# A change to a kernel

A Trainium2 kernel in raw Bass. Each change is traced through the code before it is run; then its result is given, and at the end why.

## The inputs

From the reference program:

~~~python
D_MODEL = 1024
BATCH = 1
SEQ = 256
DEPTH = 2
HEAD_DIM = 64
EPS = 1e-6
A_HEADS = 8
A_PATTERNS = ((128, 1), (512, 4), (2048, 16))
B_Q_HEADS = 8
B_KV_HEADS = 2
B_GROUP = B_Q_HEADS // B_KV_HEADS
B_WINDOW = 128
ATTN_BLOCK = 128
ROPE_THETA = 500000.0
ROT_DIM = HEAD_DIM // 4
C_HEADS = 8
C_KEY_DIM = D_MODEL // C_HEADS
C_VAL_DIM = D_MODEL // C_HEADS
C_CHUNK = 64
D_FF = (7 * D_MODEL) // 2
N_EXPERTS = 8
TOP_K = 2
MOE_BLOCK = 128
N_EVEN = (DEPTH + 1) // 2
N_ODD = DEPTH // 2
A_WIDTH = A_HEADS * HEAD_DIM
B_Q_WIDTH = B_Q_HEADS * HEAD_DIM
B_KV_WIDTH = B_KV_HEADS * HEAD_DIM
IN_ATTN = 3 * A_WIDTH + B_Q_WIDTH + 2 * B_KV_WIDTH
MIX_ATTN = A_WIDTH + B_Q_WIDTH
C_K_WIDTH = C_HEADS * C_KEY_DIM
C_V_WIDTH = C_HEADS * C_VAL_DIM
IN_REC = 2 * C_K_WIDTH + 2 * C_V_WIDTH
kernel_name = "hybrid_dilated_swa_hgrn2_moe"
~~~

The reference program's inputs, by name, type and shape:

~~~text
x: float32 [1, 256, 1024]
positions: int32 [1, 256]
g_mix: float32 [2, 1024]
g_ffn: float32 [2, 1024]
g_final: float32 [1024]
w_in_attn: float32 [1, 1024, 2304]
w_out_attn: float32 [1, 1024, 1024]
attn_sinks: float32 [1, 8]
w_in_rec: float32 [1, 1024, 4096]
rec_lower_bounds: float32 [2, 1024]
rec_norm_g: float32 [1, 1024]
w_out_rec: float32 [1, 1024, 1024]
w_gate_dense: float32 [1, 1024, 3584]
w_up_dense: float32 [1, 1024, 3584]
w_down_dense: float32 [1, 3584, 1024]
w_router: float32 [1, 1024, 8]
w_gate_moe: float32 [1, 8, 1024, 3584]
w_up_moe: float32 [1, 8, 1024, 3584]
w_down_moe: float32 [1, 8, 3584, 1024]
~~~

## The kernel

This version passes the check below. Parts that the changes do not touch are left out, as marked.

~~~python
from contextlib import ExitStack
import numpy as np
import concourse.bass as bass
from concourse import mybir
ALU = mybir.AluOpType
ACT = mybir.ActivationFunctionType
AX = mybir.AxisListType
F32 = mybir.dt.float32
F32R = mybir.dt.float32r
I32 = mybir.dt.int32
U32 = mybir.dt.uint32
U8 = mybir.dt.uint8
P = 128
TT = 2
TOK = P * TT
D = 1024
KC = D // P
EPS = 1e-6
HD = 64
AH, BH, KVH = 8, 8, 2
WIN_A, WIN_B = 128, 127
ROT = 16
THETA = 500000.0
CH = 8
FF = 3584
NE = 8
CAP = 128
UNIT = 2048
BLK = 512
RAW = 7
SPL = 3
FB = FF // BLK
FCH = FF // P
FFN_UNITS = 4 * FB + FCH // 2
LEAD = RAW + SPL
AHEAD = 3
LEVELS = 7
BIG = 3.0e38
SCALE = HD ** -0.5
GATE, UP, TR, YB = 0, 2, 4, 6
TB = (4, 5, 2, 3)
OWN = (2, 3, 4, 7)
OB = (5, 6, 4, 7)
SB, PB, VB = (0, 1), 2, (4, 5)
QKT = (0, 1, 2, 3, 6, 7, 3)
OUT_A = ((3, 6), (7, 0))
FILLER = {0: (6, 0, 0, 4), 1: (6, 1, 0, 4), 2: (7, 0, 0, 4), 3: (7, 1, 0, 4), 4: (8, 0, 0, 4), 5: (8, 1, 0, 4),
          8: (9, 0, 0, 2), 9: (9, 1, 0, 2), 11: (9, 0, 2, 4), 12: (9, 1, 2, 4),
          13: (10, 0, 0, 2), 14: (10, 0, 2, 4), 16: (10, 1, 0, 2), 17: (10, 1, 2, 4)}
SPLIT_AT = {2: 10, 4: 11, 8: 12, 16: 13}
LAST = ((TR, TR + 1), (GATE, UP))
OUT_R = ((0, 1), (6, 7))
class Tally:
    def __init__(self):
        self.count, self.per, self.var = {}, {}, None
    def at(self, key, less=0):
        c = self.count.get(key, 0) - less
        p = self.per.get(key, 0)
        return c if self.var is None or not p else self.var * p + c
    def step(self, key, by=1):
        self.count[key] = self.count.get(key, 0) + by
        return self.at(key)
    def enter(self, var, per):
        self.var, self.per, self.start = var, per, dict(self.count)
    def leave(self, rounds):
        for k in set(self.count) | set(self.per):
            got = self.count.get(k, 0) - self.start.get(k, 0)
            assert got == self.per.get(k, 0), (k, got, self.per.get(k, 0))
        self.count, self.var = dict(self.start), rounds
def spread(ap, dim, n):
    shape = list(ap.shape)
    assert shape[dim] == 1
    shape[dim] = n
    return ap.broadcast_to(shape)
def col_blocks(w, c0, n):
    v = w.rearrange("(k p) f -> p k f", p=P)
    return [v[:, h * 4:h * 4 + 4, c0:c0 + n] for h in range(2)]
def build(nc, x, positions, g_mix, g_ffn, g_final, w_in_attn, w_out_attn, attn_sinks, w_in_rec,
# ... lines 79 to 81 left out
    with ctx:
        def sb(name, shape, dt=F32):
            return ctx.enter_context(nc.sbuf_tensor(name, shape, dt))
        def sem(name):
            return ctx.enter_context(nc.semaphore(name))
# ... lines 87 to 89 left out
        X = sb("X", [P, TT, D])
        U = sb("U", [P, TT, D])
# ... lines 92 to 115 left out
        ST = sb("ST", [P, TOK], F32R)
        mk = sb("mk", [P, 3, NE])
        att = sb("att", [P, 3, 16])
        rt = sb("rt", [P, 12, TT, 8])
        rti = sb("rti", [P, TT, 8], U32)
        cols = sb("cols", [P, TT, 2 * NE + 1])
        gates = sb("gates", [P, TT, 2 * NE])
        gl = sb("gl", [P, TT])
        ebase = sb("ebase", [P, 8])
        rowf = sb("rowf", [P, 4, TT, 8])
        row_f = sb("row_f", [P, 4, TT, 2])
        row_to = sb("row_to", [P, TT, 2], U32)
        row_from = sb("row_from", [P, TT, 2], U32)
        cnt = sb("cnt", [P, 4])
        nrounds = sb("nrounds", [P, 2], I32)
        bank = [ctx.enter_context(nc.psum_tensor(f"bank{i}", [P, BLK], F32)) for i in range(8)]
        def w_at(a, n):
            return work[:, a:a + n]
        NH = 2 * AH + BH + 2 * KVH + AH
        proj = w_at(0, TT * NH * HD).rearrange("p (t h d) -> p t h d", t=TT, h=NH)
        qkT = w_at(4608, 13 * TOK).rearrange("p (c n) -> p c n", c=13)
        sc = w_at(7936, 3 * 384).rearrange("p (s n) -> p s n", s=3)
        pT = w_at(9088, 2 * 384).rearrange("p (s n) -> p s n", s=2)
        rp = w_at(9856, 4 * TT * 26 * 8).rearrange("p (s t h d) -> p s t h d", s=4, t=TT, h=26)
        mi = w_at(4608, 3 * 384).bitcast(I32).rearrange("p (s n) -> p s n", s=3)
        mf = w_at(4608 + 1152, 5 * 384).rearrange("p (s n) -> p s n", s=5)
        biasA = w_at(11520, 384)
        biasB = w_at(11904, 384)
        rows = work[0:56, 12288:12288 + P]
        qT = w_at(0, 2048)
        kT = w_at(2048, 2048)
        fT = w_at(4096, 2048)
        aT = w_at(8192, 2048)
        aX = w_at(10240, 1024)
        V = w_at(11264, 2048).rearrange("p (t n) -> p t n", t=TT)
        sq = w_at(0, 2048).rearrange("p (s n) -> p s n", s=4)
        tot = [fT] + [w_at(6144 + 2048 - (4096 >> i), 2048 >> i) for i in range(1, LEVELS)]
        xr, xr2 = w_at(12416, P), w_at(12544, P)
        H = w_at(0, TT * FF).rearrange("p (t f) -> p t f", t=TT)
        xrow = w_at(3584, D)
# ... lines 156 to 158 left out
        S = w_at(8704, TOK).rearrange("p (t c) -> p t c", t=TT)
        SL = w_at(8960, TOK).rearrange("p (t c) -> p t c", t=TT)
# ... lines 161 to 163 left out
        sent = nc.dram_tensor("sent", [(2 * NE + 1) * CAP, D], F32).ap()
        done = nc.dram_tensor("done", [2 * NE * CAP, D], F32).ap()
        outb = w_at(0, TT * D).rearrange("p (t n) -> p t n", t=TT)
        def outputs_at(t_part, h_part, j):
            return t_part[:, j, :] if j >= AH // 2 else h_part[:, j // 2, j % 2 * TOK:(j % 2 + 1) * TOK]
        def proj_place(nb, t, src):
            first = (0, AH, 28, 2 * AH, 2 * AH + BH)[nb]
            if nb == 3:
                return (proj[:, t, first:first + 8, :].rearrange("p (j a) d -> p a j d", a=2),
                        src[:].rearrange("p (a j d) -> p a j d", a=2, j=4))
            h = 4 if nb == 4 else 8
            return proj[:, t, first:first + h, :], src[:, 0:h * HD].rearrange("p (h d) -> p h d", h=h)
# ... lines 176 to 180 left out
        hi_done, lo_done = sem("hi_done"), sem("lo_done")
        hi_half, lo_half = sem("hi_half"), sem("lo_half")
        unit_done = sem("unit_done")
        full = [sem(f"full{i}") for i in range(8)]
        free = [sem(f"free{i}") for i in range(8)]
        pool_seq, act_seq, dve_seq = sem("pool_seq"), sem("act_seq"), sem("dve_seq")
        consts = sem("consts")
        sq_done = sem("sq_done")
        rs_done = sem("rs_done")
        u_done = sem("u_done")
        sg_done = sem("sg_done")
        row_done = sem("row_done")
        th_done = sem("th_done")
        x_half, x_part = sem("x_half"), sem("x_part")
        rope_r, rope_s = sem("rope_r"), sem("rope_s")
        rope_m = sem("rope_m")
        lb_e = sem("lb_e")
        lb_d = sem("lb_d")
        roped = sem("roped")
        mx_ready, ex_ready = sem("mx_ready"), sem("ex_ready")
        p_ready, pv_done, oh_done = sem("p_ready"), sem("pv_done"), sem("oh_done")
        fg_done = sem("fg_done")
        qk_done = sem("qk_done")
        tot_done = sem("tot_done")
        qp_done, near_done = sem("qp_done"), sem("near_done")
        lev_done = sem("lev_done")
        kr_done = sem("kr_done")
        osq_done, oss_done, ostd_done = sem("osq_done"), sem("oss_done"), sem("ostd_done")
        hh_done = sem("hh_done")
        wr_hi_d, wr_split = sem("wr_hi_d"), sem("wr_split")
        rt_d, rt_e = sem("rt_d"), sem("rt_e")
        mask_done, rounds_in = sem("mask_done"), sem("rounds_in")
        mk_zero, gate_set = sem("mk_zero"), sem("gate_set")
        s_done = sem("s_done")
        last_done = sem("last_done")
        y_half, yh_done, part_sq, bias_set = sem("y_half"), sem("yh_done"), sem("part_sq"), sem("bias_set")
        zero_set, zeroed, shares_set = sem("zero_set"), sem("zeroed"), sem("shares_set")
# ... lines 218 to 242 left out
        FILLS = {GATE: 4, GATE + 1: 3 + 1, UP: 4, UP + 1: 3 + 1, TR: 4, TR + 1: 3, YB: 1, YB + 1: 1}
        FULLS = {GATE + 1: 1, UP + 1: 1, TR: 4, TR + 1: 3}
        ROUND = dict([(f"fill{b}", c) for b, c in FILLS.items()] + [(f"full{b}", c) for b, c in FULLS.items()],
                     unit=FFN_UNITS)
        def level_bank(i, hf):
            return 4 + (1 + 2 * i + hf) % 4
        Y_FREED = (13, 14)
        ZEROED = 2 * NE - 1 + NE + 1
# ... lines 251 to 277 left out
            def expert_unit(u, e):
                if u >= 4 * FB:
                    return dv[:, bass.ds(e, 1), u - 4 * FB]
                b, h = u // 4, u % 2
                return (gv, uv)[u % 4 // 2][:, bass.ds(e, 1), 4 * h:4 * h + 4, b * BLK:(b + 1) * BLK]
# ... lines 283 to 302 left out
        def _(pool):
            pool.memset(ident[:], 0.0).then_inc(pool_seq, 1)
            pool.memset(tri[:], 1.0).then_inc(pool_seq, 1)
            pool.memset(ones[:], 1.0).then_inc(consts, 1)
            pool.memset(epsc[:, 0:1], EPS).then_inc(consts, 1)
            pool.memset(epsc[:, 1:2], float(np.pi / 2)).then_inc(consts, 1)
            pool.wait_ge(pool_seq, 2)
            pool.affine_select(out=ident[:], in_=ident[:], compare_op=ALU.not_equal, fill=1.0, base=0,
                               pattern=[[-1, P]], channel_multiplier=1).then_inc(consts, 1)
            pool.affine_select(out=tri[:], in_=tri[:], compare_op=ALU.is_gt, fill=0.0, base=0,
                               pattern=[[1, P]], channel_multiplier=-1).then_inc(consts, 1)
            pool.iota(slots[:], pattern=[[1, P]], base=1, channel_multiplier=0,
                      allow_small_or_imprecise_dtypes=True).then_inc(consts, 1)
            pool.iota(iota8[:], pattern=[[1, 8]], base=0, channel_multiplier=0,
                      allow_small_or_imprecise_dtypes=True).then_inc(consts, 1)
            pool.iota(mi[:, 0, 0:P], pattern=[[-1, P]], base=0, channel_multiplier=1).then_inc(consts, 1)
            pool.iota(mi[:, 0, P:3 * P], pattern=[[-1, TOK]], base=P, channel_multiplier=1).then_inc(consts, 1)
            pool.iota(mi[:, 1, 0:P], pattern=[[0, P]], base=0, channel_multiplier=1).then_inc(consts, 1)
            pool.iota(mi[:, 1, P:2 * P], pattern=[[1, P]], base=0, channel_multiplier=0).then_inc(consts, 1)
            pool.iota(mi[:, 1, 2 * P:3 * P], pattern=[[1, P]], base=0, channel_multiplier=-1).then_inc(consts, 1)
            pool.memset(mk[:, 0, :], 0.0).then_inc(mk_zero, 1)
            pool.wait_ge(unit_done, 20)
            pool.memset(zeros, 0.0).then_inc(zero_set, 1)
            pool.wait_ge(zero_set, 1)
            for r in range(1, 2 * NE):
                pool.dma_start(sent[r * CAP:(r + 1) * CAP, :], zeros).then_inc(zeroed, 16)
            for r in range(NE - 1, 2 * NE):
                pool.dma_start(done[r * CAP:(r + 1) * CAP, :], zeros).then_inc(zeroed, 16)
            pool.wait_ge(zeroed, 16 * ZEROED)
            pool.dma_start(sent[2 * NE * CAP:, :], zeros).then_inc(y_stored, 16)
            for hf in range(2):
                pool.wait_ge(fg_done, 4 * (hf + 1))
                for lev in range(1, LEVELS):
                    w = 1024 >> (lev - 1)
                    below = tot[lev - 1][:, hf * w:(hf + 1) * w].rearrange("p (n two) -> p n two", two=2)
                    if lev > 1:
                        pool.wait_ge(tot_done, hf * (LEVELS - 1) + lev - 1)
                    pool.tensor_tensor(tot[lev][:, hf * w // 2:(hf + 1) * w // 2], below[:, :, 0],
                                       below[:, :, 1], ALU.mult).then_inc(tot_done, 1)
            for j in range(4):
# ... lines 343 to 358 left out
            seq = [2]
            def link(ins):
                ins.then_inc(pool_seq, 1)
                seq[0] += 1
                pool.wait_ge(pool_seq, seq[0])
# ... lines 364 to 422 left out
        def _(act):
            n = Tally()
            def link(ins):
                ins.then_inc(act_seq, 1)
                act.wait_ge(act_seq, n.step("seq"))
            def wait_full(b):
                n.step(f"fill{b}")
                act.wait_ge(full[b], n.step(f"full{b}"))
            def wait_units(k, *banks):
                saw_product(*banks)
                act.wait_ge(unit_done, unit_at(k))
            def unit_at(k):
                return k if n.var is None else n.var * FFN_UNITS + k
            def saw_product(*banks):
                for b in banks:
                    n.step(f"fill{b}")
            def drained(*banks):
                for b in banks:
                    act.wait_ge(free[b], n.at(f"fill{b}"))
            def saw(*banks):
                for b in banks:
                    n.step(f"fill{b}")
                    n.step(f"full{b}")
            def split_to(k):
                while n.count.get("u", 0) < k:
# ... lines 448 to 455 left out
                    for half, signal in ((slice(0, UNIT // 2), hi_half), (slice(UNIT // 2, UNIT), hi_done)):
                        if u == 1:
                            act.wait_ge(head_in if signal is hi_half else loaded[0], 16)
                        act.activation(w_hi[:, (u - 1) % SPL, half], raw[:, r, half], ACT.Copy).then_inc(signal, 1)
            act.dma_start(rows[0:16, :], g_mix.rearrange("l (k p) -> (l k) p", p=P)).then_inc(gain_in, 16)
            act.dma_start(rows[16:32, :], g_ffn.rearrange("l (k p) -> (l k) p", p=P)).then_inc(small_in, 16)
# ... lines 462 to 468 left out
            def rms(k):
                for t in range(TT):
                    link(act.activation(U[:, t, :], X[:, t, :], ACT.Square, accum_out=ss[:, k, t:t + 1]))
                act.activation(ss[:, k, 2:4], ss[:, k, 0:2], ACT.Sqrt, scale=1.0 / D,
                               bias=epsc[:, 0:1]).then_inc(sq_done, 1)
            def t_hi_part(gain, first=None, parts=range(4)):
                for j in parts:
                    if j == 2 and first is not None:
                        split_to(first + 1)
                    wait_full(TB[j])
                    for c in range(2):
                        k = 2 * j + c
                        act.activation(t_hi[:, k, :], bank[TB[j]][:, c * TOK:(c + 1) * TOK], ACT.Copy,
                                       scale=col[:, gain + k:gain + k + 1]).then_inc(th_done, 1)
            saw(6, 7)
            act.wait_ge(consts, 12)
            act.activation(epsc[:, 3:4], epsc[:, 0:1], ACT.Copy)
            act.wait_ge(free[6], 1)
            t_hi_part(0, first=0)
            split_to(SPL)
            act.wait_ge(x_in, 16 * TT)
            rms(0)
            act.wait_ge(lb_d, 1)
            act.activation(lbc[:, 1:3, :], lbc[:, 1:3, :], ACT.Exp).then_inc(lb_e, 1)
            act.wait_ge(rope_r, 1)
            act.activation(rope[:, 5, :, :], rope[:, 3, :, :], ACT.Sin).then_inc(rope_s, 1)
            act.activation(rope[:, 6, :, :], rope[:, 4, :, :], ACT.Sin, scale=-1.0,
                           bias=epsc[:, 1:2]).then_inc(rope_s, 1)
            act.wait_ge(wr_in, 16)
            act.activation(wr_hi, wr[:], ACT.Copy).then_inc(wr_hi_d, 1)
            def place(nb, b):
                to, src = proj_place(nb, 0, bank[b])
                act.activation(to, src, ACT.Copy, scale=ss[:, 0, 4:5]).then_inc(free[b], 1)
            def qk_copy(j):
                c = min(2, 13 - 2 * j)
                act.activation(qkT[:, 2 * j:2 * j + c, :],
                               bank[QKT[j]][:, 0:c * TOK].rearrange("p (c n) -> p c n", c=c),
                               ACT.Copy).then_inc(free[QKT[j]], 1)
            for nb in range(2):
                split_to(nb + 2 + SPL)
                saw_product(2 * nb + 1)
                wait_units(2 * nb + 2, 2 * nb)
                if nb == 0:
                    act.wait_ge(rs_done, 1)
                place(nb, 2 * nb)
            split_to(4 + SPL)
            for j in range(4):
                wait_full(QKT[j])
                if j % 2 == 0:
                    qk_copy(j)
            split_to(6 + SPL)
            saw_product(5)
            wait_units(6, 4)
            place(2, 4)
            for s in range(AH + BH + 3):
                if s == 6:
                    wait_units(9, 3)
                    for t in range(TT):
                        to, src = proj_place(4, t, bank[3][:, t * 256:(t + 1) * 256])
                        ins = act.activation(to, src, ACT.Copy, scale=ss[:, 0, 4 + t:5 + t])
                    ins.then_inc(free[3], 1)
                    wait_full(QKT[4])
                    qk_copy(4)
                    wait_full(QKT[5])
                if s - 3 >= 0 and (s - 3) % 2 == 1:
                    j = (s - 3) // 2
                    saw_product(VB[j % 2])
                    act.wait_ge(pv_done, 2 * j + 2)
                    act.activation(outputs_at(t_hi, h_hi, j), bank[VB[j % 2]][:, 0:TOK], ACT.Copy).then_inc(oh_done, 1)
                if 0 <= s - 2 < AH + BH:
                    h = s - 2
                    wait_full(PB)
                    if h >= 2:
                        act.wait_ge(pv_done, h - 1)
                    act.activation(pT[:, h % 2, :], bank[PB][:, 0:3 * P], ACT.Copy).then_inc(free[PB], 1)
                if s < AH + BH:
                    k, g = s % 3, s >= AH
# ... lines 546 to 558 left out
                if s == AH - 1:
                    wait_full(QKT[6])
                    qk_copy(6)
                if s in SPLIT_AT:
                    split_to(SPLIT_AT[s])
            def out_proj(base, banks):
                split_to(base + 4)
                saw_product(*banks[0], *banks[1])
            def next_stage(k, gain, base, x_banks):
                split_to(base + 2)
                t_hi_part(gain, parts=(0, 1))
                if k < 3:
                    split_to(base + SPL)
                t_hi_part(gain, parts=(2, 3))
                drained(*x_banks)
                rms(k)
                act.wait_ge(rs_done, k + 1)
# ... lines 576 to 593 left out
            def hidden_hi(g):
                wait_full(TR + g % 2)
                act.activation(h_hi[:, g % 2, :], bank[TR + g % 2][:], ACT.Copy).then_inc(hh_done, 1)
            ffn_dense(13)
            next_stage(2, 8, 55, (YB, YB + 1, GATE, GATE + 1))
# ... lines 599 to 615 left out
            def evict(nb):
                saw_product(2 * nb % 4, 2 * nb % 4 + 1)
                act.wait_ge(unit_done, 63 + 2 * nb + 2)
                cs = slice(nb % 2 * BLK, (nb % 2 + 1) * BLK)
                for t in range(TT):
                    act.activation((V if nb < 2 else U)[:, t, cs], bank[2 * nb % 4 + t][:],
                                   ACT.Copy if nb < 2 else ACT.Silu,
                                   scale=ss[:, 2, 4 + t:5 + t]).then_inc(free[2 * nb % 4 + t], 1)
            def squares(t):
                for f4 in (2 * t, 2 * t + 1):
                    wait_full(OB[f4])
                    act.activation(sq[:, f4, :], bank[OB[f4]][:], ACT.Square).then_inc(osq_done, 1)
# ... lines 628 to 653 left out
            def gather_hi():
                for m, b in enumerate((GATE + 1, UP + 1)):
                    wait_full(b)
                    for c in range(4):
                        k = 4 * m + c
                        act.activation(t_hi[:, k, 0:CAP], bank[b][:, c * P:(c + 1) * P], ACT.Copy,
                                       scale=col[:, 24 + k:25 + k]).then_inc(th_done, 1)
# ... lines 661 to 664 left out
            def expert(last):
                act.activation(epsc[:, 2:3], epsc[:, 0:1], ACT.Silu)
                for b in range(FB):
# ... lines 668 to 672 left out
                    if last and b == 3:
                        wait_full(TR)
                        act.activation(ST[:], bank[TR][:, 0:TOK], ACT.Copy).then_inc(free[TR], 1)
                for g in range(2):
                    hidden_hi(g)
# ... lines 678 to 684 left out
            with act.Fori(0, before) as i:
# ... lines 686 to 688 left out
                wait_units(U0 + FFN_UNITS, YB, YB + 1)
                act.activation(ybuf[:, 0:BLK], bank[YB][:], ACT.Copy).then_inc(free[YB], 1)
                n.count["u"] = U0 + AHEAD
                n.leave(before)
            expert(True)
            act.activation(epsc[:, 2:3], epsc[:, 0:1], ACT.Sqrt)
            act.wait_ge(y_half, 1)
            act.activation(y_hi[0], bank[YB][:].rearrange("p (c n) -> p c n", c=4), ACT.Copy).then_inc(yh_done, 1)
            act.wait_ge(unit_done, unit_at(U0 + FFN_UNITS))
            act.activation(y_hi[1], bank[YB + 1][:].rearrange("p (c n) -> p c n", c=4), ACT.Copy).then_inc(yh_done, 1)
            saw_product(YB, YB + 1)
            def part_square(t, m):
                saw(LAST[t][m])
                drained(LAST[t][m])
                ms = slice(m * BLK, (m + 1) * BLK)
                act.activation(U[:, t, ms], X[:, t, ms], ACT.Square,
                               accum_out=ss[:, 4, 2 * m + t:2 * m + t + 1]).then_inc(part_sq, 1)
            part_square(0, 0)
            part_square(1, 0)
            for t in range(TT):
# ... lines 709 to 711 left out
                act.activation(ss[:, 4, 4 + t:5 + t], ss[:, 4, 2 + t:3 + t], ACT.Sqrt, scale=1.0 / D,
                               bias=ss[:, 4, 6 + t:7 + t]).then_inc(sq_done, 1)
        @block.vector
        def _(dve):
            n = Tally()
            def link(ins):
                ins.then_inc(dve_seq, 1)
                dve.wait_ge(dve_seq, n.step("seq"))
            def wait_full(b):
                n.step(f"fill{b}")
                dve.wait_ge(full[b], n.step(f"full{b}"))
            def wait_units(k, *banks):
                saw_product(*banks)
                dve.wait_ge(unit_done, unit_at(k))
            def unit_at(k):
                return k if n.var is None else n.var * FFN_UNITS + k
            def saw_product(*banks):
                for b in banks:
                    n.step(f"fill{b}")
            def drained(*banks):
                for b in banks:
                    dve.wait_ge(free[b], n.at(f"fill{b}"))
            def saw(*banks):
                for b in banks:
                    n.step(f"fill{b}")
                    n.step(f"full{b}")
            def split_to(k):
                while n.count.get("u", 0) < k:
                    u = n.count["u"] = n.count.get("u", 0) + 1
                    n.step("unit")
                    s, r = (u - 1) % SPL, (u - 1) % RAW
                    for half, ready, signal in ((slice(0, UNIT // 2), hi_half, lo_half),
                                                (slice(UNIT // 2, UNIT), hi_done, lo_done)):
                        dve.wait_ge(ready, n.at("unit"))
                        dve.tensor_tensor(w_lo[:, s, half], raw[:, r, half], w_hi[:, s, half].bitcast(F32),
                                          ALU.subtract).then_inc(signal, 1)
            def inverse_rms(k):
                dve.wait_ge(sq_done, k + 1)
                dve.reciprocal(ss[:, k, 4:6], ss[:, k, 2:4]).then_inc(rs_done, 1)
                dve.wait_ge(rs_done, k + 1)
            def t_lo_part(gain, first=None, parts=range(4)):
                for j in parts:
# ... lines 754 to 757 left out
                    for c in range(2):
# ... lines 759 to 762 left out
                        if c == 1:
                            ins.then_inc(free[TB[j]], 1)
            dve.wait_ge(consts, 12)
            dist = mi[:, 0, :]
# ... lines 767 to 772 left out
            saw(6, 7)
            dve.wait_ge(full[6], 1)
            dve.tensor_copy(col[:, 0:16], bank[6][:, 0:16]).then_inc(free[6], 1)
            dve.wait_ge(free[6], 1)
            t_lo_part(0, first=0)
            dve.wait_ge(full[7], 1)
            dve.tensor_copy(col[:, 16:56], bank[7][:, 16:56]).then_inc(free[7], 1)
            dve.wait_ge(free[7], 1)
# ... lines 781 to 833 left out
            dve.wait_ge(wr_hi_d, 1)
            dve.tensor_tensor(wr_lo, wr[:], wr_hi.bitcast(F32), ALU.subtract).then_inc(wr_split, 1)
            def place(nb, b):
                to, src = proj_place(nb, 1, bank[b])
                dve.tensor_scalar(to, src, ss[:, 0, 5:6], None, ALU.mult).then_inc(free[b], 1)
            def rotate(h0, h1, steps):
                x1, x2 = proj[:, :, h0:h1, 0:8], proj[:, :, h0:h1, 8:16]
                sin = spread(rope[:, 5].rearrange("p t (o d) -> p t o d", o=1), 2, h1 - h0)
                cos = spread(rope[:, 6].rearrange("p t (o d) -> p t o d", o=1), 2, h1 - h0)
                r = [rp[:, i, :, h0:h1, :] for i in range(4)]
                dve.tensor_tensor(r[0], x1, cos, ALU.mult).then_inc(rope_m, 1)
                dve.tensor_tensor(r[1], x2, sin, ALU.mult).then_inc(rope_m, 1)
                dve.tensor_tensor(r[2], x2, cos, ALU.mult).then_inc(rope_m, 1)
                dve.tensor_tensor(r[3], x1, sin, ALU.mult).then_inc(rope_m, 1)
                dve.wait_ge(rope_m, steps + 4)
                dve.tensor_tensor(x1, r[0], r[1], ALU.subtract).then_inc(roped, 1)
                dve.tensor_tensor(x2, r[2], r[3], ALU.add).then_inc(roped, 1)
            def qk_copy(j):
                dve.tensor_copy(qkT[:, 2 * j:2 * j + 2, :],
                                bank[QKT[j]][:].rearrange("p (c n) -> p c n", c=2)).then_inc(free[QKT[j]], 1)
            for nb in range(2):
                split_to(nb + 2 + SPL)
                saw_product(2 * nb)
                wait_units(2 * nb + 2, 2 * nb + 1)
                place(nb, 2 * nb + 1)
                if nb == 0:
                    bias_masks()
            dve.wait_ge(rope_s, 2)
            drained(0, 1, 2, 3)
            rotate(0, 2 * AH, 0)
            split_to(4 + SPL)
            for j in range(4):
                wait_full(QKT[j])
                if j % 2 == 1:
                    qk_copy(j)
            split_to(6 + SPL)
            saw_product(4)
# ... lines 871 to 874 left out
            for s in range(AH + BH + 3):
                if s == 6:
                    wait_full(QKT[4])
                    wait_full(QKT[5])
                    qk_copy(5)
                if s == AH:
                    wait_full(QKT[6])
                if s < AH + BH:
                    k, g = s % 3, s >= AH
                    if s >= 3:
                        dve.wait_ge(full[PB], n.at(f"full{PB}"))
                    wait_full(SB[s % 2])
                    bias, b = biasB if g else biasA, SB[s % 2]
# ... lines 888 to 904 left out
                if 0 <= s - 1 < AH + BH:
                    h = s - 1
                    k, g = h % 3, h >= AH
                    dve.wait_ge(ex_ready, n.step("ex", 3 if g else 2))
                    if g:
                        link(dve.tensor_tensor(att[:, k, 4:6], att[:, k, 4:6], att[:, k, 8:10], ALU.add))
# ... lines 911 to 934 left out
            def add_halves(nb, banks):
                for c in range(2):
                    for t in range(TT):
                        cs = slice(c * 256, (c + 1) * 256)
                        xb = X[:, t, nb * BLK + c * 256:nb * BLK + (c + 1) * 256]
                        dve.tensor_tensor(xb, xb, bank[banks[t]][:, cs], ALU.add).then_inc(
                            free[banks[t]] if c else x_part, 1)
            def add_to_x(t, nb, b):
                xb = X[:, t, nb * BLK:(nb + 1) * BLK]
                dve.tensor_tensor(xb, xb, bank[b][:], ALU.add).then_inc(free[b], 1)
            def hidden_lo(g):
                wait_full(TR + g % 2)
                dve.wait_ge(hh_done, n.step("hh"))
                dve.tensor_tensor(h_lo[:, g % 2, :], bank[TR + g % 2][:], h_hi[:, g % 2, :].bitcast(F32),
                                  ALU.subtract).then_inc(free[TR + g % 2], 1)
# ... lines 950 to 962 left out
            def h_block(b, t, up_bank, gate_bank, rs=None):
                drained(gate_bank)
                hb = H[:, t, b * BLK:(b + 1) * BLK]
                if rs is None:
                    dve.tensor_tensor(hb, hb, bank[up_bank][:], ALU.mult).then_inc(free[up_bank], 1)
                else:
                    dve.scalar_tensor_tensor(hb, bank[up_bank][:], rs, hb, ALU.mult, ALU.mult).then_inc(free[up_bank], 1)
# ... lines 970 to 1004 left out
            def scale_rows(to, base, j, b):
                wait_units(base + j + 1, b)
                if base == 55 and j == 0:
                    saw_product(6)
                    for c, b in enumerate((0, 6)):
                        dve.tensor_tensor(to[:, c * TOK:(c + 1) * TOK], bank[b][:, 0:TOK], rs_row[:],
                                          ALU.mult).then_inc(free[b], 1)
                    return
                dve.tensor_tensor(to[:, j * BLK:(j + 1) * BLK].rearrange("p (c n) -> p c n", c=2),
                                  bank[b][:].rearrange("p (c n) -> p c n", c=2),
                                  spread(rs_row[:].rearrange("p (c n) -> p c n", c=1), 1, 2),
                                  ALU.mult).then_inc(free[b], 1)
            def forget(j):
                dve.wait_ge(sg_done, j + 1)
                for c in range(2):
                    hd = 2 * j + c
                    fc = fT[:, hd * TOK:(hd + 1) * TOK]
                    link(dve.tensor_scalar(fc, fc, lbc[:, 6, hd:hd + 1], lbc[:, 5, hd:hd + 1], ALU.mult, ALU.add))
                    dve.tensor_scalar(kT[:, hd * TOK:(hd + 1) * TOK], fc, -1.0, 1.0, ALU.mult,
                                      ALU.add).then_inc(fg_done, 1)
            def query(j):
                dve.wait_ge(sg_done, 4 + j + 1)
                js = slice(j * BLK, (j + 1) * BLK)
                if j == 0:
                    dve.wait_ge(zeroed, 16 * ZEROED)
                    dve.wait_ge(y_stored, 16)
                dve.tensor_tensor(aT[:, js], qT[:, js], kT[:, js], ALU.mult).then_inc(qk_done, 1)
                dve.wait_ge(qk_done, j + 1)
                dve.wait_ge(fg_done, 2 * (j + 1))
                dve.tensor_tensor(qT[:, js], qT[:, js], fT[:, js], ALU.mult).then_inc(qp_done, 1)
# ... lines 1035 to 1047 left out
            query(3)
            def own(j):
                wait_full(OWN[j])
                dve.tensor_tensor(aT[:, j * BLK:(j + 1) * BLK].rearrange("p (n c) -> p n c", c=P),
                                  spread(ident[:].rearrange("p (o c) -> p o c", o=1), 1, 4),
                                  bank[OWN[j]][:].rearrange("p (n c) -> p n c", c=P),
                                  ALU.mult).then_inc(free[OWN[j]], 1)
# ... lines 1055 to 1091 left out
            def o_sums(t):
                for f4 in (2 * t, 2 * t + 1):
                    saw(OB[f4])
                    dve.wait_ge(osq_done, f4 + 1)
                    dve.reduce_sum(ss16[:, 0, t, 4 * (f4 % 2):4 * (f4 % 2) + 4],
                                   sq[:, f4, :].rearrange("p (h v) -> p h v", h=4), AX.X).then_inc(oss_done, 1)
            def o_scaled(hf):
                drained(2 * hf, 2 * hf + 1)
                for t in range(TT):
                    f4 = 2 * t + hf
                    for c in range(4):
                        hd = 4 * hf + c
                        uv = U[:, t, hd * P:(hd + 1) * P]
                        ins = dve.scalar_tensor_tensor(uv, bank[OB[f4]][:, c * P:(c + 1) * P],
                                                       ss16[:, 2, t, hd:hd + 1], uv, ALU.mult, ALU.mult)
                    ins.then_inc(free[OB[f4]], 1)
# ... lines 1108 to 1127 left out
            R = [rt[:, i] for i in range(12)]
# ... lines 1129 to 1172 left out
            def gather_lo():
                for m, b in enumerate((GATE + 1, UP + 1)):
                    wait_full(b)
                    dve.wait_ge(th_done, n.step("th", 4))
                    for c in range(4):
                        k = 4 * m + c
                        ins = dve.scalar_tensor_tensor(
                            t_lo[:, k, 0:CAP], bank[b][:, c * P:(c + 1) * P], col[:, 24 + k:25 + k],
                            t_hi[:, k, 0:CAP].bitcast(F32), ALU.mult, ALU.subtract)
                    ins.then_inc(free[b], 1)
            def scatter_add(t, banks):
                for m, b in enumerate(banks):
                    wait_full(b)
                    xb = X[:, t, m * BLK:(m + 1) * BLK]
                    dve.scalar_tensor_tensor(xb, bank[b][:], gl[:, t:t + 1], xb, ALU.mult,
                                             ALU.add).then_inc(free[b], 1)
# ... lines 1189 to 1241 left out
            for t in range(TT):
                drained(*LAST[t])
                dve.wait_ge(sq_done, 5 + t)
                link(dve.reciprocal(ss[:, 4, 4 + t:5 + t], ss[:, 4, 4 + t:5 + t]))
                for m in range(2):
# ... lines 1247 to 1250 left out
        def _(pe):
            n = Tally()
            def open_bank(b):
                last = n.at(f"fill{b}")
                n.step(f"fill{b}")
                if not (isinstance(last, int) and last == 0):
                    pe.wait_ge(free[b], last)
            def drained(*banks):
                for b in banks:
                    pe.wait_ge(free[b], n.at(f"fill{b}"))
            def unit():
                s = n.count.get("u", 0) % SPL
                n.count["u"] = n.count.get("u", 0) + 1
                pe.wait_ge(lo_half, n.step("unit"))
                return s
            def unit_rest():
                pe.wait_ge(lo_done, n.at("unit"))
            def triple(o, lh, ll, rh, rl, start, stop):
                pe.matmul(o, lh, rh, start=start, stop=False)
                pe.matmul(o, lh, rl, start=False, stop=False)
                return pe.matmul(o, ll, rh, start=False, stop=stop)
            def transposes(rows_of, halves=((), ()), parts=range(4), early=0):
                for j in parts:
# ... lines 1274 to 1278 left out
                    for c in range(2):
                        for t in range(TT):
                            k = 2 * j + c
                            last = pe.transpose(bank[TB[j]][:, c * TOK + t * P:c * TOK + (t + 1) * P],
                                                rows_of[:, t, k * P:(k + 1) * P], ident[:])
                    last.then_inc(full[TB[j]], 1)
            def cols_block(banks, tiles, n_cols=BLK, units=2, fresh=()):
                for b in banks:
                    open_bank(b)
                for h in range(units):
                    if fresh:
                        drained(*fresh[h * len(fresh) // 2:(h + 1) * len(fresh) // 2])
                    col_unit(banks, tiles, h, units, n_cols)
            def col_unit(banks, tiles, h, units, n_cols=BLK):
                s = unit()
                for t in range(tiles):
                    last = col_half(banks, t, h, units, s, n_cols)
                last.then_inc(unit_done, 1)
# ... lines 1297 to 1312 left out
            open_bank(6)
            pe.transpose(bank[6][:, 0:16], rows[0:16, :], ident[0:16, 0:16]).then_inc(full[6], 1)
            pe.wait_ge(x_in, 16 * TT)
            transposes(X)
            pe.wait_ge(small_in, 48)
            open_bank(7)
            pe.transpose(bank[7][:, 0:56], rows[:], ident[0:56, 0:56]).then_inc(full[7], 1)
            drained(6)
            for j in range(2):
                pe.matmul(bank[6][:], ident[:], X[:, 0, 0:BLK], start=True, stop=True)
            def qk_transposes(j):
                open_bank(QKT[j])
                for c in range(min(2, 13 - 2 * j)):
                    for t in range(TT):
                        hp = 2 * (2 * j + c)
                        last = pe.transpose(bank[QKT[j]][:, c * TOK + t * P:c * TOK + (t + 1) * P],
                                            proj[:, t, hp:hp + 2, :].rearrange("p h d -> p (h d)"), ident[:])
                last.then_inc(full[QKT[j]], 1)
            for nb in range(2):
                cols_block([2 * nb, 2 * nb + 1], TT, fresh=TB if nb == 0 else ())
# ... lines 1333 to 1336 left out
            col_half([4, 5], 0, 1, 2, s)
            pe.wait_ge(roped, 2)
            for j in range(4):
                qk_transposes(j)
# ... lines 1341 to 1351 left out
                        open_bank(3)
                    for k in range(KC):
                        if k == KC // 2:
                            unit_rest()
                        ws = slice(k * 256, (k + 1) * 256)
                        last = triple(bank[3][:, t * 256:(t + 1) * 256], t_hi[:, k, t * P:(t + 1) * P],
                                      t_lo[:, k, t * P:(t + 1) * P], w_hi[:, slot[0], ws], w_lo[:, slot[0], ws],
                                      k == 0, k == KC - 1)
                else:
                    if u == 9 and t == 0:
                        drained(VB[1])
                    if k0 == 0:
                        open_bank(OUT_A[u - 9][t])
                    last = col_half(OUT_A[u - 9], t, 0, 2, slot[0], mixed=True, ks=range(k0, k1))
                if t == 1 and k1 == 4:
                    last.then_inc(unit_done, 1)
            def scores(h):
                if h < AH:
                    qc, kc, half = h // 2, 4 + h // 2, h % 2
                else:
                    qc, kc, half = 8 + (h - AH) % 4, 12, (h - AH) // 4
                if h == 0:
                    drained(*QKT[0:4])
                if h == AH:
                    drained(*QKT[4:7])
                pr = slice(half * HD, (half + 1) * HD)
                b = SB[h % 2]
                open_bank(b)
                pe.matmul(bank[b][:, 0:P], qkT[pr, qc, 0:P], qkT[pr, kc, 0:P], start=True, stop=True)
                pe.matmul(bank[b][:, P:3 * P], qkT[pr, qc, P:TOK], qkT[pr, kc, :], start=True,
                          stop=True).then_inc(full[b], 1)
            slot = [0]
            for s in range(AH + BH + 3):
                if s < AH + BH and s != AH:
                    scores(s)
                if 0 <= s - 3 < AH + BH:
                    h = s - 3
                    b = VB[(h // 2) % 2]
                    vh = 28 + h if h < AH else 26 + (h - AH) // 4
                    if h == 0:
                        drained(4, 5)
                    drained(PB)
                    if h % 2 == 0:
                        open_bank(b)
                    o = bank[b][(h % 2) * HD:(h % 2 + 1) * HD, :]
                    pe.matmul(o[:, 0:TOK], proj[:, 0, vh, :], pT[:, h % 2, 0:TOK], start=True, stop=False)
                    pe.matmul(o[:, P:TOK], proj[:, 1, vh, :], pT[:, h % 2, TOK:3 * P], start=False,
                              stop=True).then_inc(pv_done, 1)
                if 0 <= s - 2 < AH + BH:
                    h = s - 2
                    pe.wait_ge(p_ready, 2 * (h + 1))
                    open_bank(PB)
                    for m in range(3):
                        last = pe.transpose(bank[PB][:, m * P:(m + 1) * P], sc[:, h % 3, m * P:(m + 1) * P],
                                            ident[:])
                    last.then_inc(full[PB], 1)
                if s == AH:
                    scores(s)
                if s == AH - 1:
                    pe.wait_ge(roped, 6)
                    qk_transposes(6)
                if s in FILLER:
                    filler(s)
                if s == 5:
                    pe.wait_ge(roped, 4)
                    qk_transposes(4)
                    qk_transposes(5)
# ... lines 1419 to 1430 left out
            def hidden_transposes(g, tiles):
                open_bank(TR + g % 2)
                per = 4 // tiles
                for c in range(per):
                    for t in range(tiles):
                        f0 = (g * per + c) * P
                        last = pe.transpose(bank[TR + g % 2][:, (c * tiles + t) * P:(c * tiles + t + 1) * P],
                                            H[:, t, f0:f0 + P], ident[:])
                last.then_inc(full[TR + g % 2], 1)
            def down_units(g, tiles, ybanks, groups, split_end=False):
                drained(TR + g % 2)
# ... lines 1442 to 1506 left out
            for first in (0, 4):
                for j in range(4):
                    if first == 0 and j == 2:
                        pe.wait_ge(row_done, 2)
                        open_bank(7)
                        pe.matmul(bank[7][:, 0:TOK], ones[:], rs_row[:], start=True, stop=True).then_inc(full[7], 1)
                    if first == j == 0:
                        s = unit()
# ... lines 1515 to 1564 left out
            def own_products(j):
                pe.wait_ge(qk_done, j + 1)
                open_bank(OWN[j])
                pe.matmul(bank[OWN[j]][:], ones[:], aT[:, j * BLK:(j + 1) * BLK], start=True,
                          stop=True).then_inc(full[OWN[j]], 1)
            def level_pair(i):
                for hf in range(2):
                    level(i, hf)
# ... lines 1573 to 1629 left out
            def warm_up(count):
                s = n.count["u"] % SPL
                pe.wait_ge(lo_done, n.at("unit") + 1)
                for j in range(count):
                    pe.matmul(bank[YB][:], t_hi[:, j % 4, 0:P], w_hi[:, s, 0:BLK], start=True, stop=True)
# ... lines 1635 to 1658 left out
            def gather():
                pe.wait_ge(s_done, TT)
                for m, b in enumerate((GATE + 1, UP + 1)):
                    open_bank(b)
                    for c in range(4):
                        k = 4 * m + c
                        for t in range(TT):
                            last = pe.matmul(bank[b][:, c * P:(c + 1) * P], X[:, t, k * P:(k + 1) * P],
                                             S[:, t, :], start=t == 0, stop=t == TT - 1)
                    last.then_inc(full[b], 1)
            def row_transposes():
                pe.wait_ge(row_block, n.step("row", 16))
                for m, b in enumerate((GATE + 1, UP + 1)):
                    open_bank(b)
                    for c in range(4):
                        k = 4 * m + c
                        last = pe.transpose(bank[b][:, c * P:(c + 1) * P], xrow[:, k * P:(k + 1) * P], ident[:])
                    last.then_inc(full[b], 1)
# ... lines 1677 to 1718 left out
_INS = ["x", "positions", "g_mix", "g_ffn", "g_final", "w_in_attn", "w_out_attn", "attn_sinks", "w_in_rec",
        "rec_lower_bounds", "rec_norm_g", "w_out_rec", "w_gate_dense", "w_up_dense", "w_down_dense",
        "w_router", "w_gate_moe", "w_up_moe", "w_down_moe"]
def kernel(**inputs):
# ... lines 1723 to 1728 left out
    for name in _INS:
        a = _np.ascontiguousarray(inputs[name])
        arrays[f"in_{name}_dram"] = a
        args.append(nc.dram_tensor(f"in_{name}_dram", a.shape, _mybir.dt.from_np(a.dtype), kind="ExternalInput").ap())
    shape = inputs["x"].shape
    out = nc.dram_tensor("out_0_dram", shape, _mybir.dt.float32, kind="ExternalOutput").ap()
# ... lines 1735 to 1738 left out
~~~

## The check

Each version is built for the chip and then run in the instruction-level simulator with its race detector on. The run must end, and the outputs must be finite and agree with the reference within bounds. A version can fail by a data race, a semaphore race, a deadlock, NaN or inf, wrong values, a read of memory that it has not written, or a refusal by the build. The simulator fills memory that was never written with NaN and refuses most reads of bytes that still belong to an earlier tile.

## Change 1, to the kernel above

~~~diff
--- before.py
+++ after.py
@@ -134,6 +134,8 @@
         NH = 2 * AH + BH + 2 * KVH + AH
         proj = w_at(0, TT * NH * HD).rearrange("p (t h d) -> p t h d", t=TT, h=NH)
         qkT = w_at(4608, 13 * TOK).rearrange("p (c n) -> p c n", c=13)
+        k_pad = U[:].rearrange("p t d -> p (t d)").rearrange("p (c two n) -> p c two n", c=4, two=2)
+        kv_pad = w_at(12672, 2 * TOK).rearrange("p (two n) -> p two n", two=2)
         sc = w_at(7936, 3 * 384).rearrange("p (s n) -> p s n", s=3)
         pT = w_at(9088, 2 * 384).rearrange("p (s n) -> p s n", s=2)
         rp = w_at(9856, 4 * TT * 26 * 8).rearrange("p (s t h d) -> p s t h d", s=4, t=TT, h=26)
@@ -196,7 +198,7 @@
         rope_m = sem("rope_m")
         lb_e = sem("lb_e")
         lb_d = sem("lb_d")
-        roped = sem("roped")
+        roped, pad_zero = sem("roped"), sem("pad_zero")
         mx_ready, ex_ready = sem("mx_ready"), sem("ex_ready")
         p_ready, pv_done, oh_done = sem("p_ready"), sem("pv_done"), sem("oh_done")
         fg_done = sem("fg_done")
@@ -321,6 +323,11 @@
             pool.iota(mi[:, 1, P:2 * P], pattern=[[1, P]], base=0, channel_multiplier=0).then_inc(consts, 1)
             pool.iota(mi[:, 1, 2 * P:3 * P], pattern=[[1, P]], base=0, channel_multiplier=-1).then_inc(consts, 1)
             pool.memset(mk[:, 0, :], 0.0).then_inc(mk_zero, 1)
+            pool.wait_ge(sq_done, 1)
+            for hh in range(2):
+                other = slice((1 - hh) * HD, (2 - hh) * HD)
+                pool.memset(k_pad[other, :, hh, :], 0.0).then_inc(pad_zero, 1)
+                pool.memset(kv_pad[other, hh, :], 0.0).then_inc(pad_zero, 1)
             pool.wait_ge(unit_done, 20)
             pool.memset(zeros, 0.0).then_inc(zero_set, 1)
             pool.wait_ge(zero_set, 1)
@@ -500,6 +507,16 @@
                 to, src = proj_place(nb, 0, bank[b])
                 act.activation(to, src, ACT.Copy, scale=ss[:, 0, 4:5]).then_inc(free[b], 1)
             def qk_copy(j):
+                if j in (2, 6):
+                    for hh in range(2):
+                        own = slice(hh * HD, (hh + 1) * HD)
+                        if j == 2:
+                            ins = act.activation(k_pad[own, 0:2, hh, :],
+                                                 bank[QKT[j]][own, :].rearrange("p (c n) -> p c n", c=2), ACT.Copy)
+                        else:
+                            ins = act.activation(kv_pad[own, hh, :], bank[QKT[j]][own, 0:TOK], ACT.Copy)
+                    ins.then_inc(free[QKT[j]], 1)
+                    return
                 c = min(2, 13 - 2 * j)
                 act.activation(qkT[:, 2 * j:2 * j + c, :],
                                bank[QKT[j]][:, 0:c * TOK].rearrange("p (c n) -> p c n", c=c),
@@ -849,6 +866,13 @@
                 dve.tensor_tensor(x1, r[0], r[1], ALU.subtract).then_inc(roped, 1)
                 dve.tensor_tensor(x2, r[2], r[3], ALU.add).then_inc(roped, 1)
             def qk_copy(j):
+                if j == 3:
+                    for hh in range(2):
+                        own = slice(hh * HD, (hh + 1) * HD)
+                        ins = dve.tensor_copy(k_pad[own, 2:4, hh, :],
+                                              bank[QKT[j]][own, :].rearrange("p (c n) -> p c n", c=2))
+                    ins.then_inc(free[QKT[j]], 1)
+                    return
                 dve.tensor_copy(qkT[:, 2 * j:2 * j + 2, :],
                                 bank[QKT[j]][:].rearrange("p (c n) -> p c n", c=2)).then_inc(free[QKT[j]], 1)
             for nb in range(2):
@@ -1367,19 +1391,18 @@
                     last.then_inc(unit_done, 1)
             def scores(h):
                 if h < AH:
-                    qc, kc, half = h // 2, 4 + h // 2, h % 2
+                    qc, keys_of = h // 2, k_pad[:, h // 2, h % 2, :]
                 else:
-                    qc, kc, half = 8 + (h - AH) % 4, 12, (h - AH) // 4
+                    qc, keys_of = 8 + (h - AH) % 4, kv_pad[:, (h - AH) // 4, :]
                 if h == 0:
+                    pe.wait_ge(pad_zero, 4)
                     drained(*QKT[0:4])
                 if h == AH:
                     drained(*QKT[4:7])
-                pr = slice(half * HD, (half + 1) * HD)
                 b = SB[h % 2]
                 open_bank(b)
-                pe.matmul(bank[b][:, 0:P], qkT[pr, qc, 0:P], qkT[pr, kc, 0:P], start=True, stop=True)
-                pe.matmul(bank[b][:, P:3 * P], qkT[pr, qc, P:TOK], qkT[pr, kc, :], start=True,
-                          stop=True).then_inc(full[b], 1)
+                pe.matmul(bank[b][:, 0:P], qkT[:, qc, 0:P], keys_of[:, 0:P], start=True, stop=True)
+                pe.matmul(bank[b][:, P:3 * P], qkT[:, qc, P:TOK], keys_of, start=True, stop=True).then_inc(full[b], 1)
             slot = [0]
             for s in range(AH + BH + 3):
                 if s < AH + BH and s != AH:
~~~

### Trace

1. The diff, hunk by hunk.
- Hunk 1 adds `k_pad`, a view of `U` as [128, 4, 2, 256] fp32, and `kv_pad = w_at(12672, 512)` as [128, 2, 256].
- Hunk 2 adds the semaphore `pad_zero`.
- Hunk 3: Pool waits on `sq_done >= 1`, then runs four memsets on 64 partitions each of `k_pad` and `kv_pad`, each adding 1 to `pad_zero`.
- Hunk 4: ACT `qk_copy` for j = 2 (bank `QKT[2]` = 2) writes `k_pad[own, 0:2, hh]`; for j = 6 (bank 3) it writes `kv_pad[own, hh]`. `free` is incremented on the second copy.
- Hunk 5: DVE `qk_copy(3)` (bank 3) writes `k_pad[own, 2:4, hh]` and increments `free[3]` on the second copy.
- Hunk 6: PE `scores` contracts over 128 partitions with `keys_of` as the moving operand, and waits `pad_zero >= 4` at h = 0.

2. Shapes and space. `U` holds 2 × 1024 = 2048 elements per partition, and 4 × 2 × 256 = 2048. `kv_pad` spans columns 12672 to 13184 of `work`. The printed views end with `xr2 = w_at(12544, P)` at 12672 and `V = w_at(11264, 2048)` at 13312, so `work` reaches past 13184 and no allocation grows. `kv_pad` overlaps only `V` among the printed views. `wr_hi`, `wr_lo`, `zeros` and `rope` are defined in lines left out.

3. Values. `qk_transposes(2)` puts chunks 4 and 5 (`hp` = 8, 10) in bank 2, and j = 3 puts chunks 6 and 7 in bank 3. Old `kc = 4 + h // 2` becomes `k_pad` index c = `h // 2`: chunk 4 → c 0, chunk 7 → c 3.
- h = 0: `k_pad[:, 0, 0]` has keys on partitions 0–63 and zeros on 64–127.
- h = 5: c 2, hh 1, keys on 64–127 from the DVE copy.
- h = 15: `qc` = 11, `kv_pad[:, 1]`, chunk 12 (`hp` = 24, partitions 64–127 are head 25).
The other head's query rows meet zeros. Those rows are finite only if written: chunks 0–3 come from `qk_copy(0)` and `(1)`, and 8–11 from `qk_copy(4)` and `(5)`, all on full partitions. The sums equal the old 64-row sums.

4. Who writes each byte before the first read? For hh = 0, `other` = 64:128 and `own` = 0:64; for hh = 1, `other` = 0:64 and `own` = 64:128. Memsets cover all four c, copies cover c 0:2 and 2:4. So every byte of both views has one writer, and Pool's bytes are disjoint from the copies' bytes. The two `k_pad` memsets also differ in partitions and columns. Is `qkT` chunk 4–7 or 12 still read? Among printed lines only `scores` read them, and it no longer does.

5. Does the `k_pad` memset race the first `rms(0)`? That writes `U[:, t, :]` under `link`, which waits on `act_seq` after each Square; the Sqrt then increments `sq_done`. `pool.wait_ge(sq_done, 1)` therefore follows both writes. ACT's own copy into `k_pad` comes after those links. DVE's copy follows `drained(0, 1, 2, 3)`, which includes ACT's `place(0, 0)` increment of `free[0]`, issued after the links completed.

6. Can the new Pool wait hang? It stands after the twelve `consts` increments and `mk_zero`. `rms(0)` needs `consts`, `free[6]`, `t_hi_part`, `split_to(SPL)` and `x_in`, none of which lies later on Pool's printed stream. The next Pool wait is `unit_done >= 20`, which needs `scores`, which needs `pad_zero` = 4, already issued above it. No cycle forms. A later `sq_done` increment cannot meet the wait first: `rms(1)` lies behind PE's attention, which lies behind `pad_zero`.

7. PE reads. `pe.wait_ge(pad_zero, 4)` is the full count of the four increments. `drained(*QKT[0:4])` waits on `free[2]` and `free[3]`; `drained(*QKT[4:7])` at h = 8 waits on `free[6]`, `free[7]`, `free[3]`. Each `qk_copy` still increments `free` once, so the Tally counts hold. The increment sits on the hh = 1 copy only. Does it cover the hh = 0 copy? The Trainium skill, "PSUM — Partial Sum Buffer", states that the ScalarE, VectorE and GpSimdE queues are strict FIFO and that an update attached to an engine instruction fires on its completion. Both copies are datapath instructions on one such queue, and neither reads what the other writes. The same page's warning concerns increments on a trailing nop, which is not used here.

8. Bank conflicts. Bank 2 at j = 2 is read by ACT alone, bank 3 at j = 3 by DVE alone, bank 3 at j = 6 by ACT alone, each behind `wait_full(QKT[j])`. PE reopens them through `open_bank`, which waits on the `free` increment of step 7. No pair of engines meets on a bank.

9. Later writers of the reused bytes. The next printed write of `U` is `rms(1)` in `next_stage`, after `drained(*x_banks)`. Before it ACT passes `act.wait_ge(pv_done, 2 * j + 2)` with j = 7, value 16, at s = 18. The PV matmul of h = 15 is issued after `scores(15)` at s = 15, and the Trainium skill, "TensorE: Matmul & The Clock Gate", states that matmuls start and end in program order; the keys are read by the matmul itself as the moving operand. `V` is written by ACT in `evict`, later still, which settles `kv_pad` too. `ffn_dense`, `filler` and `col_half` are partly left out and are not guessed at.

10. Earlier users of columns 12672–13184. No printed view is live there during attention: `rows` ends at 12416, `biasB` at 12288. The early ACT write `wr_hi` goes to a view that is left out, so it cannot be placed.

11. Legality. Pool memsets target SBUF, fp32. Partition ranges start at 0 or 64 and span 64, taken from dim 0. Input and output of each copy start on the same partition. The DVE copy has one PSUM input and no second SBUF input, so the quadrant hang does not apply. The strided output `k_pad[own, 0:2, hh, :]` steps 512 elements inside the row. The matmuls are fp32 by fp32 (`work` gives `biasA` and `proj` as plain operands, `U` is F32), K = 128, N = 128 and 256, inside one bank. `start=True` on the second matmul clears bits, not data, and nothing accumulates after it. One more semaphore stays below the 256 on the core, of which some are reserved.

12. Weighing. No printed line shows an unordered pair, an unwritten byte, a wrong index or a cycle. The residual risks are an unseen view over 12672–13184 and the single increment after two copies. The riskiest new access is the Pool memset into `U`, closed by `pool.wait_ge(sq_done, 1)` before it and `pe.wait_ge(pad_zero, 4)` after it. The forecast is a pass.

Verdict before the run: it passes the check (chance of passing: 77 in 100).

### Result

The version failed with a data race.

~~~text
RaceCondition: Serialization hazard (Pool instruction with Q7 core 4 writing SBUF partitions 64-79 then Pool instruction with Q7 core 0 writing SBUF partitions 64-79): the earlier instruction is Pool instruction #20 and engine Pool is only synchronized with Pool instructions through #19 when the current instruction issues; two Q7 cores both reading, or both writing, the same 16 SBUF partitions at the same time can corrupt data and hang the Pool engine (seen on trn2 hardware). Make the Pool engine wait for the earlier instruction's completion before it issues the current one.
Earlier instruction:
I-695 :  PL Memset out=[dt.float32@mk_set:[[24, 128], [1, 8]]] mode=Const constant=0  update:S[mk_zero]++1
Current instruction:
I-697 :  PL Memset wait:S[sq_done]>=1 out=[dt.float32@U_set+131072:[[2048, 64], [512, 4], [1, 256]]] mode=Const constant=0  update:S[pad_zero]++1
~~~

## Trying a fix

The message pairs two Pool memsets. The earlier, #20, clears `mk[:, 0, :]` on 128 partitions, so Q7 core 4 writes partitions 64-79. The current one is the first `k_pad[other, :, hh, :]` memset, with `other` = 64:128 at hh = 0; cores are counted from its start partition, so core 0 writes 64-79. `pool.wait_ge(sq_done, 1)` follows ACT's `consts` wait and therefore orders Pool only through #19; no printed line waits for `mk_zero`. The change's memset starting at partition 64 set this off. A repair must make Pool wait for #20 before issuing it, and `mk_zero` already signals that completion. Among the four new memsets the two starts cover disjoint partitions. The later full-height `zeros` memset is behind `unit_done >= 20`, which PE reaches only after `pad_zero >= 4`, so it needs no further wait.

~~~diff
--- before.py
+++ after.py
@@ -324,4 +324,5 @@
             pool.iota(mi[:, 1, 2 * P:3 * P], pattern=[[1, P]], base=0, channel_multiplier=-1).then_inc(consts, 1)
             pool.memset(mk[:, 0, :], 0.0).then_inc(mk_zero, 1)
+            pool.wait_ge(mk_zero, 1)
             pool.wait_ge(sq_done, 1)
             for hh in range(2):
~~~

Pool now holds the first memset at partition 64 until the `mk` memset has completed, so cores 4 and 0 cannot write partitions 64-79 together. The semaphore is raised by an instruction just above the wait, so no cycle forms, and no count changes. The remaining risk is a second fault hidden by the first: a left-out view over columns 12672 to 13184 of `work`, or another unseen user of `U`. A pass is the likelier outcome. Chance of passing: 82 in 100.

The patched version passed the check.

The run confirms that `pool.wait_ge(mk_zero, 1)` cures the named race and that no further order is needed for this check; the patched version was not run on a chip. The whole padding change stays, and only the `mk` memset's overlap with the first `k_pad` memset is given up. That no printed line waits for `mk_zero` does not settle it for the whole kernel: the left-out lines are unseen. That the `zeros` memset is "full-height" is inferred from the DMAs that copy `zeros` into `CAP` = 128 rows; the view itself is left out.

## Why change 1 failed

Two Q7 cores must not both write, or both read, the same 16 partitions unordered, even where their bytes are disjoint; the rule is the message's. Before the change, the iota and the `mk` memset around that point spanned all 128 partitions, so each partition kept its core. The Trainium skill, "GPSIMD Engine Reference", agrees that consecutive Pool instructions are no barrier between cores. This pair was not run on a chip.

The trace in hindsight. No step compared the first new memset with the Pool instruction before it. Step 6 noted that the wait "stands after the twelve `consts` increments and `mk_zero`", but asked only whether it can hang.

Step 4 rested on "every byte of both views has one writer", assuming disjoint bytes suffice on Pool. Step 11 treated "Partition ranges start at 0 or 64" as a matter of legality alone. Step 12 named `pool.wait_ge(sq_done, 1)` as closing the memset into `U`; that wait orders it against ACT's `rms(0)`, not against the `mk` memset. Its sentence "No printed line shows an unordered pair" was therefore false.

Step 7's "strict FIFO" holds for GpSimdE only within each Q7 core. The patched version passed with one wait more, so steps 5 and 7 hold in the check on the order against `rms(0)` and on the single increment after two copies. The pass also shows no conflict over columns 12672 to 13184, the risk that steps 10 and 12 left open.

To carry over. Pool's Q7 cores are counted from the start partition of the operand. When two Pool compute instructions have operands with different start partitions, and both write, or both read, the same 16 partitions through different cores, check that the later one is issued only after the earlier one's completion, most directly by a wait on the earlier one's semaphore, even where the two use different tensors. A wait on another engine's semaphore covers only those Pool instructions whose completion that engine had itself waited for, directly or through others.
